# A change to a kernel

A Trainium2 kernel in Tile. Each change is traced through the code before it is run; then its result is given, and at the end why.

## The inputs

From the reference program:

~~~python
D_MODEL = 1024
BATCH = 1
SEQ = 512
DEPTH = 1
CHUNK = 64
D_BRANCH = D_MODEL // 2
D_CONV = D_BRANCH
CONV_WIDTH = 3
D_RWKV = D_BRANCH
RWKV_HEAD_DIM = 64
RWKV_HEADS = D_RWKV // RWKV_HEAD_DIM
DECAY_LORA = 64
AICL_LORA = 64
GATE_LORA = 128
MEM_LEN = 256
MEM_HEADS = 4
D_MEM = D_BRANCH
MEM_HEAD_DIM = D_MEM // MEM_HEADS
N_BRANCH = 3
D_IN_PROJ = 3 * D_CONV + 3 * D_RWKV + D_MEM
N_GROUPS = 8
EXPERTS_PER_GROUP = 8
N_EXPERTS = N_GROUPS * EXPERTS_PER_GROUP
TOP_K = 2
D_EXPERT = 512
ROUTE_BLOCK = 128
NORM_EPS = 1e-6
GN_EPS = 64e-5
kernel_name = "hybrid_conv_rwkv7_memxattn_hmoe_block"
~~~

The reference program's inputs, by name, type and shape:

~~~text
x: float32 [1, 512, 1024]
mem: float32 [1, 256, 1024]
g_mix: float32 [1, 1024]
g_mem: float32 [1, 1024]
w_in: float32 [1, 1024, 3584]
conv_w: float32 [1, 512, 3]
mu_rkv: float32 [1, 3, 512]
mu_wag: float32 [1, 3, 1024]
w_lora1: float32 [1, 1024, 64]
w_lora2: float32 [1, 64, 512]
w0: float32 [1, 512]
a_lora1: float32 [1, 1024, 64]
a_lora2: float32 [1, 64, 512]
a0: float32 [1, 512]
g_lora1: float32 [1, 1024, 128]
g_lora2: float32 [1, 128, 512]
k_k: float32 [1, 512]
k_a: float32 [1, 512]
r_k: float32 [1, 8, 64]
ln_x_w: float32 [1, 512]
ln_x_b: float32 [1, 512]
w_kv_mem: float32 [1, 1024, 1024]
w_branch: float32 [1, 3, 512, 1024]
w_gate: float32 [1, 1024, 3072]
b_gate: float32 [1, 3072]
w_o: float32 [1, 1024, 1024]
g_ffn: float32 [1, 1024]
w_router_group: float32 [1, 1024, 8]
b_router_group: float32 [1, 8]
w_router_expert: float32 [1, 1024, 64]
b_router_expert: float32 [1, 64]
w_exp_gate: float32 [1, 64, 1024, 512]
w_exp_up: float32 [1, 64, 1024, 512]
w_exp_down: float32 [1, 64, 512, 1024]
g_final: float32 [1024]
~~~

## The kernel

This version passes the check below. Parts that the changes do not touch are left out, as marked.

~~~python
from contextlib import ExitStack
from itertools import chain, islice
import concourse.bass as bass
import concourse.tile as tile
from concourse import mybir
from concourse._compat import with_exitstack
F32 = mybir.dt.float32
F32R = mybir.dt.float32r
I32 = mybir.dt.int32
U32 = mybir.dt.uint32
AF = mybir.ActivationFunctionType
OP = mybir.AluOpType
AX = mybir.AxisListType
BF = mybir.dt.bfloat16
PSUM = bass.MemoryType.PSUM
T, D, MEM = 512, 1024, 256
NT, ND = T // 128, D // 128
HD, C, NC = 64, 64, 8
DEC = 0.6065306597126334
EPS, GN_EPS = 1e-6, 64e-5
def _spans(widths):
    out, o = {}, 0
    for n, w in widths:
        out[n] = (o, o + w)
        o += w
    return out, o
_COLS = [("g_mix", 8), ("g_mem", 8), ("mu_wag", 24), ("conv_w", 12), ("mu_rkv", 12), ("w0", 4),
         ("a0", 4), ("k_k", 4), ("k_a", 4), ("r_k", 4), ("b_gate", 24), ("g_ffn", 8)]
PV, NPV = _spans(_COLS)
_CC = [("bones", 128), ("mask_e", 128), ("mask_o", 128), ("strict", 64), ("id2", 64)]
CC, NCC = _spans(_CC)
_RC = [("iota", 128), ("tri", 128), ("e64", 64), ("b16", 16)]
RC, NRC = _spans(_RC)
NG, NO = 32, 16
CAP = 64
EV, OD = slice(0, 64), slice(64, 128)
@with_exitstack
def block_kernel(ctx, tc, I, out, dbg=None):
    nc = tc.nc
    const = ctx.enter_context(tc.tile_pool(name="const", bufs=1))
    ident = const.tile([128, 128], F32, name="ident")
    sr = const.tile([128, 1], F32, name="sr")
    one = const.tile([128, 1], F32, name="one")
    nc.vector.memset(one, 1.0)
    nc.scalar.activation(sr, one, AF.Sqrt)
    def par(name, i=0, n=None):
        a, b = PV[name]
        return pv[:, a + i:(b if n is None else a + i + n)]
    def f(ap):
        return ap.bitcast(F32)
    cnt = [0]
    psum = ctx.enter_context(tc.tile_pool(name="psum", bufs=1, space=PSUM))
    pro = ctx.enter_context(ExitStack())
    keep = pro.enter_context(tc.tile_pool(name="keep", bufs=1))
    wpool = {"f": pro.enter_context(tc.tile_pool(name="wf", bufs=2))}
    def split(hi, lo, src):
        nc.scalar.activation(hi, src, AF.Copy)
        nc.vector.tensor_tensor(lo, src, f(hi), op=OP.subtract)
    def split_w(src, shape, tag="f"):
        n = 3 if tag == "f" else 2
        wh = wpool[tag].tile([128] + shape, F32R, name="wh", bufs=n)
        wl = wpool[tag].tile([128] + shape, F32R, name="wl", bufs=n)
        nc.scalar.activation(wh, src, AF.Copy)
        cnt[0] += 1
        eng = nc.gpsimd if cnt[0] % 3 else nc.vector
        eng.tensor_tensor(wl, src, f(wh), op=OP.subtract)
        return wh, wl
    def mm3(ps, wh, wl, xh, xl, nk, first=True, last=True, skip=False):
        for k in range(nk):
            for i, (w, x) in enumerate(((wh, xh), (wh, xl), (wl, xh))):
                nc.tensor.matmul(ps, w(k), x(k), start=first and k == 0 and i == 0,
                                 stop=last and k == nk - 1 and i == 2, skip_group_check=skip)
    def dense_t(ps, t, xh, xl, nk=8, tag="f", first=True, last=True, skip=False):
        for k0 in range(0, nk, 4):
            wh, wl = split_w(t[:, k0:k0 + 4], [4, 128], tag)
            mm3(ps, lambda k: wh[:, k], lambda k: wl[:, k], lambda k: xh(k0 + k), lambda k: xl(k0 + k), 4,
                first=first and k0 == 0, last=last and k0 + 4 == nk, skip=skip)
    def fetch(src, nk=8, tag="f"):
        ts = []
        for k0 in range(0, nk, 4):
            ts.append(wpool[tag].tile([128, 4, 128], F32, name="wsrc", bufs=4))
            nc.sync.dma_start(ts[-1], src[:, k0:k0 + 4])
        return ts
    def dense(ps, src, xh, xl, nk=8, tag="f", first=True, ts=None):
        for k0 in range(0, nk, 4):
            t = ts[k0 // 4] if ts else fetch(src[:, k0:k0 + 4], 4, tag)[0]
            dense_t(ps, t, lambda k: xh(k0 + k), lambda k: xl(k0 + k), 4, tag, first and k0 == 0, k0 + 4 == nk, not first)
    def acc_r(nm="pr", n=T):
        return psum.tile([128, n], F32, name=nm, bufs=2)
    pv = keep.tile([128, NPV], F32, name="pv")
    z = [keep.tile([128, T], F32, name=f"z{m}") for m in range(ND)]
    keep2 = pro.enter_context(ExitStack())
    yk = keep2.enter_context(tc.tile_pool(name="yk", bufs=1))
    yr = [yk.tile([128, T], F32, name=f"yr{k}") for k in range(4)]
    hpool = pro.enter_context(ExitStack())
    wpool["r"] = hpool.enter_context(tc.tile_pool(name="wr", bufs=2))
    big = hpool.enter_context(tc.tile_pool(name="big", bufs=1))
    hh = big.tile([128, ND, T], F32R, name="hh")
    hl = big.tile([128, ND, T], F32R, name="hl")
    H1 = lambda k: hh[:, k]
    H2 = lambda k: hl[:, k]
    def rows(xs, src, *ts):
        for t in ts:
            nc.sync.dma_start(xs[:, t], src[t * 128:(t + 1) * 128])
    def norm_t(pool, xs, n, g, th, tl):
        ss = pool.tile([128, n], F32, name="ss")
        for t in range(n):
            junk = pool.tile([128, D], F32, name="junk")
# ... lines 109 to 112 left out
            nc.scalar.activation(s, s, AF.Sqrt)
            nc.vector.tensor_scalar(xs[:, t], xs[:, t], s, None, op0=OP.mult)
        nk = 4 // n
        for k0 in range(0, ND, nk):
            ps = psum.tile([128, nk, n, 128], F32, name="pr" if k0 // nk % 2 else "pt", bufs=2)
# ... lines 118 to 124 left out
    rw = hpool.enter_context(tc.tile_pool(name="rw", bufs=1))
    cst = rw.tile([128, NCC], F32, name="cst")
    bones, mask_e, mask_o, strict, id2 = (cst[:, CC[n][0]:CC[n][1]] for n, _ in _CC)
    fil = hpool.enter_context(tc.tile_pool(name="fil", bufs=1))
    hpv = rw.tile([128, NPV], F32, name="hpv")
    def half(name, i):
        a = PV[name][0] + i
        return hpv[:, a:a + 1]
    def kept(nm, o, n=4, dt=F32R):
        return [keep.tile([128, T], dt, name=f"{nm}{k}", tag=f"y{o + k}") for k in range(n)]
    ymh, yml = kept("ymh", 0), kept("yml", 4)
    with ExitStack() as attn:
        kv = attn.enter_context(tc.tile_pool(name="kv", bufs=1))
        km = kv.tile([128, 2, 4, MEM], F32R, name="km")
        vm = kv.tile([128, 2, 2, 512], F32R, name="vm")
        with tc.tile_pool(name="xin", bufs=1) as xin, tc.tile_pool(name="mem", bufs=1) as mp:
            mh = mp.tile([128, ND, MEM], F32R, name="mh")
            ml = mp.tile([128, ND, MEM], F32R, name="ml")
            xm = mp.tile([128, 2, D], F32, name="xm")
            xs = xin.tile([128, NT, D], F32, name="xs")
# ... lines 145 to 153 left out
            for h in range(4):
                ps = acc_r("pr", MEM)
                dense(ps, I["w_k"][h], lambda k: mh[:, k], lambda k: ml[:, k], tag="r",
                      ts=wk[h] if h < 2 else None)
                split(km[:, 0, h], km[:, 1, h], ps)
            norm_t(xin, xs, NT, "g_mix", hh, hl)
            pvs = [psum.tile([128, T], F32, name=nm) for nm in ("pc", "pco")]
            for k in range(ND):
                wv = wpool["r"].tile([128, 512], F32, name="wv", tag="wsrc", bufs=4)
                nc.sync.dma_start(wv, I["w_v"][k * 128:(k + 1) * 128])
                wh, wl = split_w(wv, [512], "r")
                for m in range(2):
                    ms = slice(m * 128, (m + 1) * 128)
                    nc.tensor.matmul(pvs[m], mh[:, k, ms], wh, start=k == 0, stop=False)
                    nc.tensor.matmul(pvs[m], mh[:, k, ms], wl, start=False, stop=False)
# ... lines 169 to 171 left out
        at = attn.enter_context(tc.tile_pool(name="att", bufs=1))
        sc = 128.0 ** -0.5
        ah = at
        for h in range(4):
            q = ah.tile([128, 2, T], F32R, name="q", bufs=2)
# ... lines 177 to 179 left out
            P = ah.tile([128, NT, MEM], F32, name="P", bufs=2)
            st = ah.tile([128, 2, NT], F32, name="st", bufs=2)
            for t2 in range(2):
                ps = psum.tile([128, 2, MEM], F32, name="pt", bufs=2)
                for i in range(2):
                    ts = slice((2 * t2 + i) * 128, (2 * t2 + i + 1) * 128)
                    mm3(ps[:, i], lambda k: q[:, 0, ts], lambda k: q[:, 1, ts],
                        lambda k: km[:, 0, h], lambda k: km[:, 1, h], 1)
                s = st[:, :, 2 * t2:2 * t2 + 2]
                nc.vector.tensor_reduce(s[:, 0], ps, axis=AX.X, op=OP.max)
                nc.vector.tensor_scalar(s[:, 0], s[:, 0], -sc, None, op0=OP.mult)
                for i in range(2):
                    nc.scalar.activation(P[:, 2 * t2 + i], ps[:, i], AF.Exp, scale=sc, bias=s[:, 0, i:i + 1],
                                         accum_out=s[:, 1, i:i + 1])
                nc.vector.reciprocal(s[:, 1], s[:, 1])
                for i in range(2):
                    nc.vector.tensor_scalar(P[:, 2 * t2 + i], P[:, 2 * t2 + i], s[:, 1, i:i + 1], None, op0=OP.mult)
            PT = ah.tile([128, 2, 2, T], F32R, name="PT")
            for m in range(2):
# ... lines 199 to 202 left out
            ps = acc_r("pr")
            hs = slice(h * 128, (h + 1) * 128)
            mm3(ps, lambda k: vm[:, 0, k, hs], lambda k: vm[:, 1, k, hs], lambda k: PT[:, 0, k], lambda k: PT[:, 1, k], 2)
            split(ymh[h], yml[h], ps)
    nc.vector.tensor_scalar(hpv, pv, 0.5, None, op0=OP.mult)
    nc.scalar.dma_start(cst, I["cst"])
    tw = rw.tile([128, T], F32, name="tw")
    sgt = rw.tile([128, T], F32, name="sgt")
    w2 = rw.tile([128, 2, 512], F32, name="w2")
# ... lines 212 to 214 left out
    with tc.tile_pool(name="lora", bufs=1) as lo:
        w1 = lo.tile([128, 8, 256], F32, name="w1")
        for nm, c0, n in (("w_lora1", 0, 64), ("a_lora1", 64, 64), ("g_lora1", 128, 128)):
            nc.sync.dma_start(w1[:, :, c0:c0 + n], I[nm].rearrange("(k p) c -> p k c", p=128))
        wq = lo.tile([128, 8, 256], F32, name="wq")
# ... lines 220 to 223 left out
        nc.vector.tensor_tensor(w1, w1, wq, op=OP.subtract)
        for i in range(2):
            cs = slice(i * 128, (i + 1) * 128)
            ps = acc_r()
            dense_t(ps, wq[:, :, cs], H1, H2, tag="r")
            qs = lo.tile([128, 1 + T], F32, name="qs", bufs=2)
# ... lines 230 to 233 left out
            if i == 0:
                nc.vector.tensor_tensor(tw, ps, qs[:, 0:T], op=OP.add)
                nc.scalar.activation(tw[0:64], tw[0:64], AF.Tanh)
            else:
                nc.vector.tensor_tensor(sgt, ps, qs[:, 0:T], op=OP.add)
                nc.scalar.activation(sgt, sgt, AF.Tanh, scale=0.5)
                nc.vector.tensor_scalar(sgt, sgt, 0.5, 0.5, op0=OP.mult, op1=OP.add)
    omu = rw.tile([128, 12], F32, name="omu")
    nc.vector.tensor_scalar(omu, par("mu_rkv"), -1.0, 1.0, op0=OP.mult, op1=OP.add)
    lnw = rw.tile([128, 4, HD], F32, name="lnw")
    lnb = rw.tile([128, 4, HD], F32, name="lnb")
    for nm, t in (("ln_x_w", lnw), ("ln_x_b", lnb)):
        v = I[nm].rearrange("o (q e j c) -> o q e j c", q=2, e=2, j=2)
        for e, rows in ((1, EV), (0, OD)):
            nc.scalar.dma_start(t[rows].rearrange("p (q j) c -> p q j c", q=2),
                                v[:, :, e].to_broadcast([64, 2, 2, HD]))
    def rwkv_pass(rp, ps_):
        AR = rp.tile([128, 2, NC, 4, C], F32, name="AR")
        E2 = rp.tile([128, 2, 2, NC, 128], F32, name="E2")
        U = rp.tile([128, 2, NC, C], F32, name="U", tag="uy")
        V = rp.tile([128, 2, 64 + T + 64], F32, name="V")
        bon = rp.tile([128, 2, NC], F32, name="bon")
        nc.vector.memset(V[:, :, 0:64], 0.0)
        nc.vector.memset(V[:, :, 64 + T:], 0.0)
        for j in range(2):
            p = 2 * ps_ + j
            def two(nm):
                t = rp.tile([128, 2, T], F32, name=nm, tag="b4", bufs=4)
                return t[:, 0], t[:, 1]
            r, kx = two("rk")
            for i, dst in ((1, kx), (0, r), (2, V[:, j, 64:64 + T])):
                ps = acc_r()
                dense(ps, I["w_in"][12 + 4 * i + p], H1, H2, tag="r")
                sh = rp.tile([128, 1 + T], F32, name="sh")
# ... lines 268 to 271 left out
            sa = rp.tile([128, 2, T], F32, name="sa", tag="b4", bufs=4)
            sg, ai = sa[:, 0], sa[:, 1]
            twh = rp.tile([128, 2, T], F32R, name="twh", tag="BK")
# ... lines 275 to 284 left out
            for c in range(NC):
                cs = slice(c * C, c * C + C)
                nc.vector.tensor_tensor_scan(cum[:, cs], one.to_broadcast([128, C]), sg[:, cs], 0.0, OP.mult, OP.add)
            nc.scalar.activation(WI, cum, AF.Exp, scale=-DEC)
# ... lines 289 to 291 left out
            WE, IW = sg, cum
# ... lines 293 to 295 left out
            nc.tensor.matmul(ps, bones, sq, start=True, stop=True)
            nc.vector.tensor_scalar(sq, ps, 1e-24, None, op0=OP.max)
            nc.vector.reciprocal(sq, sq)
            nc.scalar.activation(sq, sq, AF.Sqrt)
# ... lines 300 to 304 left out
            pb = psum.tile([128, NC], F32, name="pr", bufs=2)
# ... lines 306 to 310 left out
            BK = rp.tile([128, NC, 2, C], F32, name="BK", tag="BK")
            def ch(t, rows):
                return t[rows].rearrange("p (c t) -> p c t", t=C)
            for rows, sa, sd, sr, sb, sk in ((EV, 0, 1, 2, 0, 1), (OD, 3, 2, 1, 1, 0)):
                nc.vector.scalar_tensor_tensor(AR[rows, j, :, sa], ch(kk, rows), -1.0, ch(WE, rows),
# ... lines 316 to 321 left out
            for c2 in range(NC // 2):
                cc = slice(2 * c2, 2 * c2 + 2)
                pts = [psum.tile([128, 2, 256], F32, name="pt", bufs=2) for e in range(2)]
                for i in range(2):
# ... lines 326 to 337 left out
        NB = 2 * NC
        Uf = U.rearrange("p j c t -> p (j c) t")
        Ub = rp.tile([128, 32, 32], F32, name="Ub", tag="b4", bufs=4)
        Xb = rp.tile([128, 32, 32], F32, name="Xb", tag="b4", bufs=4)
        for b in range(4):
            rows = slice(32 * b, 32 * b + 32)
            o = (b % 2) * 32
            src = Uf[rows, :, o:o + 32].rearrange("s c t -> s t c")
# ... lines 346 to 349 left out
        for s in range(31):
            n = 31 - s
            tmp = rp.tile([128, 256], F32, name="tmp")
# ... lines 353 to 356 left out
        X1 = rp.tile([128, 32, 32], F32, name="X1", tag="b4", bufs=4)
        XT = Ub
        Xt = rp.tile([128, NB, C], F32, name="Xt")
        nc.vector.transpose(XT.rearrange("p a b -> p (a b)"), Xb.rearrange("p a b -> p (a b)"))
        nc.vector.transpose(X1.rearrange("p a b -> p (a b)"), Xb.rearrange("p t k -> p k t"))
        for b in range(4):
            rows = slice(32 * b, 32 * b + 32)
            o = (b % 2) * 32
            nc.scalar.activation(Xt[rows, :, o:o + 32], XT[rows, :, 0:NB].rearrange("k t c -> k c t"), AF.Copy)
            if b % 2:
                nc.gpsimd.memset(Xt[rows, :, 0:32], 0.0)
        W2 = rp.tile([128, NB, 32], F32, name="W2", tag="b4", bufs=4)
        for e in range(2):
            r0, r1 = slice(64 * e, 64 * e + 32), slice(64 * e + 32, 64 * e + 64)
            pw = psum.tile([128, NB, 32], F32, name="pr", bufs=2)
            for c in range(NB):
                nc.tensor.matmul(pw[r1, c], Uf[r0, c, 32:64], X1[r0, :, c], start=True, stop=True)
            nc.scalar.activation(W2[r1], pw[r1], AF.Copy)
            pw = psum.tile([128, NB, 32], F32, name="pr", bufs=2)
# ... lines 376 to 378 left out
        Y = rp.tile([128, NC, 2, HD], F32, name="Y", tag="uy")
        bv = rp.tile([128, NC, 2, HD], F32, name="bv", tag="b4", bufs=4)
        RV = {}
        def window(w):
            pw = psum.tile([128, 2, 128], F32, name="pr", bufs=2)
            for j in range(2):
                nc.tensor.transpose(pw[:, j], V[:, j, 64 + w * C:64 + w * C + 128], ident)
            if w < NC - 1:
                RV[w + 1] = rp.tile([128, 2, 2, 2, HD], F32, name="RV", bufs=3)
                nc.scalar.activation(RV[w + 1][OD, :, 0], pw[OD, :, 0:64].unsqueeze(2).to_broadcast([64, 2, 2, HD]), AF.Copy)
            if w >= 0:
                nc.scalar.activation(RV[w][EV, :, 1], pw[EV, :, 64:128].unsqueeze(2).to_broadcast([64, 2, 2, HD]), AF.Copy)
                for rows, e in ((EV, 1), (OD, 0)):
                    nc.gpsimd.tensor_tensor(bv[rows, w], RV[w][rows, :, e, 0],
                                            bon[rows, :, w:w + 1].to_broadcast([64, 2, HD]), op=OP.mult)
        window(-1)
        window(0)
        for c in range(NC):
            R = RV[c]
            pch = psum.tile([128, 3, 2, 64], F32, name="pc")
            pco = psum.tile([128, 2, 64], F32, name="pco")
            RH = rp.tile([128, 2, HD], F32, name="RH")
            HE = ((0, EV, OD), (1, OD, EV))
            for e, rows, krows in HE:
                kr = slice(0, 128) if c else krows
                for j in range(2):
                    nc.tensor.matmul(pch[rows, 0, j], AR[kr, j, c, 3 * e], R[kr, j, e, 0], start=True, stop=True)
# ... lines 406 to 413 left out
            for e, rows, _ in HE:
                for j in range(2):
                    o = pco[:, j] if e else pch[:, 2, j]
                    nc.tensor.matmul(o, E2[:, j, e, c], R[:, j, e, 1], start=True, stop=c == 0)
                    if c:
# ... lines 419 to 425 left out
        st = rp.tile([128, 2, NC, 2], F32, name="st")
        Yq = rp.tile([128, NC, 2, HD], F32, name="Yq", tag="b4", bufs=4)
        bc = lambda a: a.unsqueeze(3).to_broadcast([128, NC, 2, HD])
        nc.vector.tensor_reduce(st[:, 0], Y, axis=AX.X, op=OP.add)
        nc.vector.tensor_scalar(st[:, 1], st[:, 0], 1.0 / HD, None, op0=OP.mult)
        nc.vector.tensor_tensor(Y, Y, bc(st[:, 1]), op=OP.subtract)
        nc.scalar.activation(Yq, Y, AF.Square)
# ... lines 433 to 442 left out
        sgh = rp.tile([128, 2, T], F32R, name="sgh", tag="BK")
        split(sgh[:, 0], sgh[:, 1], sgt)
        g2h, g2l = split_w(w2[:, 1, ps_ * 256:ps_ * 256 + 256], [256], "r")
        for i in range(2):
            m = 2 * ps_ + i
            ps = acc_r()
            ms = slice(i * 128, i * 128 + 128)
            mm3(ps, lambda k: g2h[:, ms], lambda k: g2l[:, ms], lambda k: sgh[:, 0], lambda k: sgh[:, 1], 1)
            nc.scalar.activation(yr[m], ps, AF.Copy)
        for hf in range(2):
            ps = psum.tile([128, 4, 2, C], F32, name="pr", bufs=2)
# ... lines 454 to 459 left out
    with tc.tile_pool(name="rp", bufs=1) as rp:
        rwkv_pass(rp, 0)
        rwkv_pass(rp, 1)
    def gate(n, m, dst):
        ps = acc_r("pf")
        dense(ps, I["w_gate"][8 * n + m], H1, H2)
        nc.scalar.activation(dst, ps, AF.Tanh, scale=0.5, bias=half("b_gate", 8 * n + m))
    def proj(n, m, yh, yl, g, first, eng=nc.gpsimd):
        ps = acc_r("pf")
        dense(ps, I["w_branch"][8 * n + m], lambda k: yh[k], lambda k: yl[k], 4)
        nc.vector.scalar_tensor_tensor(g, g, 1.0, ps, op0=OP.add, op1=OP.mult)
        if not first:
            eng.tensor_tensor(z[m], z[m], g, op=OP.add)
# ... lines 473 to 477 left out
    for ct in range(4):
        ps = acc_r("pf")
        dense(ps, I["w_in"][4 + ct], H1, H2)
        cu = fil.tile([128, T + 2], F32, name="cu")
# ... lines 482 to 486 left out
        cv = fil.tile([128, T], F32, name="cv")
        nc.vector.tensor_scalar(cv, cu[:, 0:T], par("conv_w", ct, 1), None, op0=OP.mult)
        for i in (1, 2):
            nc.vector.scalar_tensor_tensor(cv, cu[:, i:i + T], par("conv_w", 4 * i + ct, 1), cv,
# ... lines 491 to 495 left out
    for m in range(ND):
        g = fil.tile([128, T], F32, name="g", bufs=2)
# ... lines 498 to 503 left out
    late = ctx.enter_context(tc.tile_pool(name="late", bufs=1, side="right"))
    nb = late.tile([128, 65], I32, name="nb")
    gft = late.tile([128, 8], F32, name="gft")
    nc.scalar.dma_start(gft, I["g_ffn"].rearrange("o (p k) -> p (o k)", p=128))
    rc = late.tile([128, NRC], F32, name="rc")
    nc.scalar.dma_start(rc, I["rc"])
    iota, tri, e64, b16 = (rc[:, RC[n][0]:RC[n][1]] for n, _ in _RC)
    rb = late.tile([128, 72], F32, name="rb")
    nc.scalar.dma_start(rb, I["b_r"].to_broadcast([128, 72]))
    identb = late.tile([128, 128], BF, name="identb")
    nc.vector.tensor_copy(identb, ident)
    nov = late.tile([128, NO + 1], I32, name="nov")
    sl = late.tile([128, 2, NT], F32, name="sl")
    vals = late.tile([128, 2, NT, 6], BF, name="vals")
    RING = (6, 2, 1)
    ring = [ctx.enter_context(tc.tile_pool(name="ringa", bufs=1, side="right"))]
    nload = [0]
    ready = []
    def slot(shape):
        i = nload[0] % sum(RING)
        nload[0] += 1
        return ring[0 if i < RING[0] else 1 if i < RING[0] + RING[1] else 2].tile(shape, F32, name=f"w{i}")
    def wload(src, parts=1):
        w = slot([128, 4096])
        n = 4096 // parts
        ready.append(w)
        for i in range(parts):
            nc.sync.dma_start(w[:, i * n:i * n + n], src[:, i * n:i * n + n])
            yield
    def w_in_p(w, e):
        return w[e].rearrange("(p k) c -> p (k c)", p=128)
    def group_loads(g, parts=1):
        for n in ("w_exp_gate", "w_exp_up", "w_exp_down"):
            ld = [wload(w_in_p(I[n], 2 * g + a), parts) for a in range(2)]
            yield from zip(*ld) if g == NG - 1 else chain(*ld)
    def ahead(n):
        for _ in range(n):
            next(first)
    first = chain(group_loads(0, 4), group_loads(1, 4))
    yrl = [late.tile([128, T], F32R, name="yrl0", tag="acc")]
    zl = [late.tile([128, T], F32R, name="zl0", tag="l2")]
    yrh, zh = [], []
    yp = ExitStack()
    ypool = yp.enter_context(tc.tile_pool(name="yp", bufs=1))
    for k in range(4):
        if k:
            yrl.append(yk.tile([128, T], F32R, name=f"yrl{k}", tag=f"yr{k - 1}"))
        yrh.append(ypool.tile([128, T], F32R, name=f"yrh{k}"))
        split(yrh[k], yrl[k], yr[k])
    for m in range(ND):
        proj(1, m, yrh, yrl, G1[m], False, nc.vector)
        if m:
            zl.append(keep.tile([128, T], F32R, name=f"zl{m}", tag=f"z{m - 1}"))
        zh += kept("zh", m, 1)
        nc.scalar.activation(zh[m], z[m], AF.Copy, scale=0.5)
        nc.vector.scalar_tensor_tensor(zl[m], z[m], 0.5, f(zh[m]), op0=OP.mult, op1=OP.subtract)
        ahead(1)
    yp.close()
    keep2.close()
    acc = late.tile([128, NT, D], F32, name="acc", tag="acc")
    xb = ctx.enter_context(tc.tile_pool(name="xb", bufs=1, side="right"))
    xb = [xb.tile([128, NT, ND, 128], BF, name=f"xb{i}") for i in range(3)]
    tp = pro.enter_context(tc.tile_pool(name="tp", bufs=2))
    wr = tp.tile([128, ND, 72], F32, name="wr", bufs=1)
    nc.scalar.dma_start(wr, I["w_r"])
    nc.vector.tensor_tensor(wr, wr, par("g_ffn").unsqueeze(2).to_broadcast([128, ND, 72]), op=OP.mult)
    sqs = tp.tile([128, T], F32, name="sqs", bufs=1)
    lg = psum.tile([128, NT, 80], F32, name="lg", tag="pc")
    for m in range(ND):
        xs = wpool["f"].tile([128, NT, 128], F32, name="xs", tag="wsrc", bufs=4)
        nc.sync.dma_start(xs, I["x"].rearrange("(t p) d -> p t d", p=128)[:, :, m * 128:m * 128 + 128])
        ps = acc_r("pf")
        for t in range(NT):
            nc.tensor.matmul(ps[:, t * 128:(t + 1) * 128], xs[:, t], ident, is_transpose=True,
                             start=t == 0, stop=False, skip_group_check=True)
        dense(ps, I["w_o"][m], lambda k: zh[k], lambda k: zl[k], first=False)
        ahead(2)
        x2t = tp.tile([128, T], F32, name="x2t")
        nc.scalar.activation(x2t, ps, AF.Copy)
        sq = sqs if m == 0 else tp.tile([128, T], F32, name="sq")
        nc.scalar.activation(sq, ps, AF.Square)
        if m == 1:
            sr = tp.tile([128, 1], F32, name="sr", bufs=1)
            nc.scalar.activation(sr, sq[:, 0:1], AF.Sqrt)
        for t in range(NT):
            nc.tensor.matmul(lg[:, t, 0:72], x2t[:, t * 128:(t + 1) * 128], wr[:, m], start=m == 0 and t == 0,
                             stop=False, skip_group_check=True)
        if 0 < m < ND - 1:
            nc.gpsimd.tensor_tensor(sqs, sqs, sq, op=OP.add)
        if m >= ND - 2:
            s = sqs if m == ND - 2 else sq
            for t in range(NT):
                nc.tensor.matmul(lg[:, t, 72:73], s[:, t * 128:(t + 1) * 128], one, start=False,
                                 stop=m == ND - 1 and t == NT - 1, skip_group_check=True)
        pt = acc_r("pr")
        for t in range(NT):
            nc.tensor.transpose(pt[:, t * 128:(t + 1) * 128], x2t[:, t * 128:(t + 1) * 128], ident)
        nc.scalar.activation(acc[:, :, m * 128:m * 128 + 128], pt.rearrange("p (t c) -> p t c", t=NT), AF.Copy)
        ptv = pt.rearrange("p (t q k) -> p t k q", t=NT, k=ND)
        xv = [x[:, :, :, 16 * m:16 * m + 16] for x in xb]
        d = tp.tile([128, NT, ND, 16], F32, name="d", bufs=1)
        nc.scalar.activation(xv[0], ptv, AF.Copy)
        nc.vector.tensor_tensor(d, ptv, xv[0], op=OP.subtract)
        nc.scalar.activation(xv[1], d, AF.Copy)
        nc.gpsimd.tensor_tensor(xv[2], d, xv[1], op=OP.subtract)
    pro.close()
    mo = ctx.enter_context(tc.tile_pool(name="mo", bufs=1))
    lat = ExitStack()
    lp = lat.enter_context(tc.tile_pool(name="lat", bufs=1))
    ring.append(ctx.enter_context(tc.tile_pool(name="ringb", bufs=1, side="right")))
    ahead(4)
    V = nc.vector
    rs = lp.tile([128, NT], F32, name="rs")
    V.tensor_scalar(rs, lg[:, :, 72], 1.0 / D, EPS, op0=OP.mult, op1=OP.add)
    V.reciprocal(rs, rs)
    nc.scalar.activation(rs, rs, AF.Sqrt)
    L = lp.tile([128, NT, 72], F32, name="L")
    for t in range(NT):
        V.scalar_tensor_tensor(L[:, t], lg[:, t, 0:72], rs[:, t:t + 1], rb, op0=OP.mult, op1=OP.add)
    def small(nm, *shape, dt=F32):
        return lp.tile([128] + list(shape), dt, name=nm)
    def last(a, n):
        return a.unsqueeze(len(a.shape)).to_broadcast(list(a.shape) + [n])
    def top(nm, x, n):
        v = small(nm + "v", NT, 8)
        i = small(nm + "i", NT, 8, dt=U32)
        for t in range(NT):
            V.max(v[:, t], x[:, t, 0:n])
        for t in range(NT):
            V.max_index(i[:, t], v[:, t], x[:, t, 0:n])
        return v, i
    eight = iota[:, 0:8].unsqueeze(1).to_broadcast([128, NT, 8])
    gv, gi = top("g", L, 8)
    off = small("off", NT, 8)
    V.tensor_tensor(off, eight, gi[:, :, 0:1].to_broadcast([128, NT, 8]), op=OP.not_equal)
    E = small("E", NT, 64)
    V.scalar_tensor_tensor(E.rearrange("p t (g e) -> p t g e", e=8), last(off, 8), -3.0e38,
                           L[:, :, 8:72].rearrange("p t (g e) -> p t g e", e=8), op0=OP.mult, op1=OP.add)
    ev, ei = top("e", E, 64)
    O = small("O", 2, NT, 64, dt=BF)
    for i in range(2):
        V.tensor_tensor(O[:, i], iota[:, 0:64].unsqueeze(1).to_broadcast([128, NT, 64]),
                        ei[:, :, i:i + 1].to_broadcast([128, NT, 64]), op=OP.is_equal)
    A = small("A", NT, 64, dt=BF)
    V.tensor_tensor(A, O[:, 0], O[:, 1], op=OP.add)
    trib = small("trib", 128, dt=BF)
    nc.gpsimd.tensor_copy(trib, tri)
    oneb = small("oneb", 128, dt=BF)
    nc.gpsimd.memset(oneb, 1.0)
    pos = psum.tile([128, NT + 1, 64], F32, name="pos", tag="pco")
    for t in (NT, 0, 1, 2, 3):
        for u in range(min(t + 1, NT)):
            nc.tensor.matmul(pos[:, t], trib if u == t else oneb, A[:, u], start=u == 0, stop=u == min(t, NT - 1))
    comb = small("comb", 2, NT)
    eg = small("eg", NT, 8)
    V.tensor_tensor(eg, L[:, :, 0:8], gv[:, :, 0:1].to_broadcast([128, NT, 8]), op=OP.subtract)
    nc.scalar.activation(eg, eg, AF.Exp)
    p2 = small("p2", NT)
    V.tensor_tensor(p2, ev[:, :, 1], ev[:, :, 0], op=OP.subtract)
    nc.scalar.activation(p2, p2, AF.Exp)
    sg_ = small("sgs", NT)
    V.tensor_reduce(sg_, eg, axis=AX.X, op=OP.add)
    V.scalar_tensor_tensor(comb[:, 0], p2, 1.0, sg_, op0=OP.add, op1=OP.mult)
    V.reciprocal(comb[:, 0], comb[:, 0])
    V.tensor_tensor(comb[:, 1], comb[:, 0], p2, op=OP.mult)
    d = small("d", 2, NT, 2)
    V.tensor_copy(d[:, :, :, 0], comb)
    V.tensor_copy(d[:, :, :, 1], rs.unsqueeze(1).to_broadcast([128, 2, NT]))
    vv = vals.rearrange("p i t (c j) -> p i t c j", j=3)
    for j in range(3):
        V.tensor_copy(vv[:, :, :, :, j], d)
        if j < 2:
            V.tensor_tensor(d, d, vv[:, :, :, :, j], op=OP.subtract)
    ci = small("ci", 64, dt=I32)
    nc.gpsimd.memset(nb[:, 0:1], 0)
    m64 = small("m64", 1)
    nc.gpsimd.memset(m64, -float(CAP))
    ge = small("ge", 64)
    V.tensor_scalar(ci, pos[:, NT], float(127 - CAP), None, op0=OP.add)
    V.tensor_scalar(nb[:, 1:], ci, -128, None, op0=OP.bitwise_and)
    V.tensor_tensor_scan(ge, m64.to_broadcast([128, 64]), nb[:, 0:64], float(NG * 128), OP.add, OP.add)
    pe = small("pe", NT, 64)
    V.tensor_tensor(pe, pos[:, 0:NT], e64.unsqueeze(1).to_broadcast([128, NT, 64]), op=OP.add)
    sv = small("sv", NT, 64)
    V.scalar_tensor_tensor(sv, pos[:, 0:NT], float(CAP), ge.unsqueeze(1).to_broadcast([128, NT, 64]),
                           op0=OP.is_ge, op1=OP.mult)
    V.tensor_tensor(sv, sv, pe, op=OP.add)
    Os = mo.tile([128, 2, NT, 64], F32, name="Os", tag="ht")
    V.tensor_tensor(Os, O, sv.unsqueeze(1).to_broadcast([128, 2, NT, 64]), op=OP.mult)
    V.tensor_reduce(sl, Os, axis=AX.X, op=OP.add)
    lat.close()
    ring.append(ctx.enter_context(tc.tile_pool(name="ringc", bufs=1)))
    oe = late.tile([128, 2, NT, 128], BF, name="oe", tag="l2")
    iotab = iota.unsqueeze(1).to_broadcast([128, NT, 128])
    def select(at, base):
        oT = mo.tile([128, NT, 128], BF, name="oT", bufs=2)
        sg = mo.tile([128, 2, NT], F32, name="sg", bufs=2)
        V.tensor_scalar(sg, at, base, None, op0=OP.subtract)
        for i in range(2):
            V.tensor_tensor(oe[:, i], iotab, last(sg[:, i], 128), op=OP.is_equal)
        V.tensor_tensor(oT, oe[:, 0], oe[:, 1], op=OP.add)
        xgt = mo.tile([128, ND, 128], F32, name="xgt")
        for k4 in range(0, ND, 4):
            ps = psum.tile([128, 4, 128], F32, name="pt", bufs=2)
            for k in range(4):
                for t in range(NT):
                    for j, x in enumerate(xb):
                        nc.tensor.matmul(ps[:, k], x[:, t, k4 + k], oT[:, t], start=t == 0 and j == 0,
                                         stop=t == NT - 1 and j == 2)
            V.tensor_tensor(xgt[:, k4:k4 + 4], ps, last(gft[:, k4:k4 + 4], 128), op=OP.mult)
        ps = psum.tile([128, 6], F32, name="pf", bufs=2)
        for i in range(2):
            for t in range(NT):
                nc.tensor.matmul(ps, oe[:, i, t], vals[:, i, t], start=i == 0 and t == 0, stop=i == 1 and t == NT - 1)
        wr = mo.tile([128, 2], F32, name="wr", bufs=2)
        V.tensor_reduce(wr, ps.rearrange("p (c j) -> p c j", j=3), axis=AX.X, op=OP.add)
        oh = mo.tile([128, T], F32R, name="oh", bufs=2)
        ps = acc_r("pf")
        for t in range(NT):
            nc.tensor.matmul(ps[:, t * 128:(t + 1) * 128], oT[:, t], identb, start=True, stop=True)
        nc.scalar.activation(oh, ps, AF.Copy)
        return xgt, wr[:, 0:1], wr[:, 1:2], oh
    def norm(t, gfin):
        o = slot([128, D])
        s = mo.tile([128, 1], F32, name="s", bufs=4)
        nc.scalar.activation(o, acc[:, t], AF.Square, accum_out=s)
        nc.vector.tensor_scalar(s, s, 1.0 / D, EPS, op0=OP.mult, op1=OP.add)
        nc.vector.reciprocal(s, s)
        nc.scalar.activation(s, s, AF.Sqrt)
        if t < 1:
            nc.scalar.activation(o, acc[:, t], AF.Copy, scale=s)
            nc.gpsimd.tensor_tensor(o, o, gfin, op=OP.mult)
        for n in range(2):
            cs = slice(n * 512, n * 512 + 512)
            if t >= 1:
                nc.vector.scalar_tensor_tensor(o[:, cs], acc[:, t, cs], s, gfin[:, cs], op0=OP.mult, op1=OP.mult)
            nc.sync.dma_start(out[t * 128:(t + 1) * 128, cs], o[:, cs])
    def mlp(sel, wg, wu, wd, rows, gfin=None):
        xgt, wcol, rcol, oh = sel
        pg, pu = (psum.tile([128, 512], F32, name=nm) for nm in ("pc", "pco"))
        for ps, w in ((pg, wg), (pu, wu)):
            for k in range(8):
                for a, r in enumerate(rows):
                    nc.tensor.matmul(ps[r], xgt[:, k, r], w[a][:, k * 512:(k + 1) * 512],
                                     start=k == 0, stop=k == 7, skip_group_check=True)
        hid = mo.tile([128, 512], F32, name="hid")
        nc.scalar.activation(hid, pg, AF.Silu, scale=rcol)
        nc.vector.scalar_tensor_tensor(hid, pu, rcol, hid, op0=OP.mult, op1=OP.mult)
        ht = mo.tile([128, 4, 128], F32, name="ht")
        ps = psum.tile([128, 4, 128], F32, name="pt", bufs=2)
        for k in range(4):
            nc.tensor.transpose(ps[:, k], hid.rearrange("s (p k) -> s k p", k=4)[:, k], ident)
        nc.scalar.activation(ht, ps, AF.Copy)
        if gfin is not None:
            sr = mo.tile([128, 1], F32, name="sr")
            nc.scalar.activation(sr, hid[:, 0:1], AF.Square)
            nc.scalar.activation(sr, sr, AF.Sqrt)
        py = [psum.tile([128, 512], F32, name="pr", bufs=2) for n in range(2)]
        for k in range(4):
            for a, r in enumerate(rows):
                for n in range(2):
                    nc.tensor.matmul(py[n][r], ht[:, k, r], wd[a][:, k * 1024 + n * 512:k * 1024 + n * 512 + 512],
                                     start=k == 0, stop=k == 3, skip_group_check=True)
        for n in range(2):
            yh = mo.tile([128, 512], F32R, name="yh")
            yl = mo.tile([128, 512], F32R, name="yl")
            nc.scalar.activation(yh, py[n], AF.Copy, scale=wcol)
            nc.vector.scalar_tensor_tensor(yl, py[n], wcol, f(yh), op0=OP.mult, op1=OP.subtract)
            for t in range(NT):
                pm = acc_r("pf")
                nc.tensor.matmul(pm, oh[:, t * 128:(t + 1) * 128], yh, start=True, stop=False)
                nc.tensor.matmul(pm, oh[:, t * 128:(t + 1) * 128], yl, start=False, stop=True)
                a = acc[:, t, n * 512:(n + 1) * 512]
                nc.vector.tensor_tensor(a, a, pm, op=OP.add)
                if gfin is not None and n == 1:
                    norm(t, gfin)
    def overflow():
        n_over = nc.values_load(nov[0:1, NO:NO + 1], min_val=0, max_val=NO)
        at = mo.tile([128, 2, NT], F32, name="at")
        V.tensor_scalar(at, sl, 128.0 * NG, None, op0=OP.subtract)
        with tc.For_i(0, n_over, 1):
            e = nc.values_load(nov[0:1, 0:1], engines=[mybir.EngineType.SP], min_val=0, max_val=63)
            for n in ("w_exp_gate", "w_exp_up", "w_exp_down"):
                for _ in wload(I[n][bass.ds(e, 1)].rearrange("o (p k) c -> p (o k c)", p=128)):
                    pass
            mlp(select(at, 0.0), *[[w] for w in ready[6:]], (slice(0, 128),))
            del ready[6:]
            nload[0] -= 3
            V.tensor_scalar(at, at, 128.0, None, op0=OP.subtract)
            sh = mo.tile([128, NO], I32, name="sh")
            V.tensor_copy(sh[:, 0:NO - 1], nov[:, 1:NO])
            V.tensor_copy(nov[:, 0:NO - 1], sh[:, 0:NO - 1])
    HALF = (slice(0, 64), slice(64, 128))
    for g in range(NG):
        loads = () if g == 0 else first if g == 1 else group_loads(g, 4 if g == NG - 1 else 1)
        if g == NG // 2:
            for _ in loads:
                pass
            overflow()
        for _ in loads:
            pass
        if g == NG - 1:
            gfin = slot([128, D])
            nc.sync.dma_start(gfin, I["g_final"].unsqueeze(0).to_broadcast([128, D]))
        w, ready[:6] = ready[:6], []
        mlp(select(sl, 128.0 * g), w[0:2], w[2:4], w[4:6], HALF, gfin if g == NG - 1 else None)
        if g == 0:
            bs = mo.tile([128, 65], F32, name="bs", tag="oh", bufs=2)
            nof = mo.tile([128, NO + 1], F32, name="nof")
            V.tensor_tensor_scan(bs, one.to_broadcast([128, 65]), nb, 0.0, OP.mult, OP.add)
            V.tensor_scalar(bs, bs, 1.0 / 128, None, op0=OP.mult)
            for h in range(0, NO, 8):
                be = mo.tile([128, 8, 64], F32, name="be", tag="yl")
                V.tensor_tensor(be, bs[:, 1:65].unsqueeze(1).to_broadcast([128, 8, 64]), last(b16[:, h:h + 8], 64), op=OP.is_le)
                V.tensor_reduce(nof[:, h:h + 8], be, axis=AX.X, op=OP.add)
            V.tensor_scalar(nof[:, 0:NO], nof[:, 0:NO], 63.0, None, op0=OP.min)
            V.tensor_copy(nof[:, NO:NO + 1], bs[:, 64:65])
            V.tensor_copy(nov, nof)
def _tiles(w):
    import numpy as np
    k, n = w.shape[0] // 128, w.shape[1] // 128
    return np.ascontiguousarray(w.reshape(k, 128, n, 128).transpose(2, 1, 0, 3))
def _pack(inp):
    import numpy as np
    def nat(v):
        return v.reshape(-1, 128).T
    def pair(v):
        return v.reshape(-1, 2, 2, 2, 64).transpose(0, 1, 3, 2, 4).reshape(-1, 128).T
    cols = {
        "g_mix": nat(inp["g_mix"]), "g_mem": nat(inp["g_mem"]), "mu_wag": nat(inp["mu_wag"]),
        "conv_w": nat(inp["conv_w"].reshape(512, 3).T), "mu_rkv": pair(inp["mu_rkv"].reshape(3, 512)),
        "b_gate": nat(inp["b_gate"]), "g_ffn": nat(inp["g_ffn"]),
    }
    for n in ("w0", "a0", "k_k", "k_a", "r_k"):
        cols[n] = pair(inp[n].reshape(1, 512))
    return np.ascontiguousarray(np.concatenate([cols[n] for n, _ in _COLS], axis=1))
def _consts():
    import numpy as np
    p = np.arange(128)
    t = np.arange(64)
    s = (p % 64)[:, None]
    incl = (s <= t).astype(np.float32)
    one = np.ones((128, 64), np.float32)
    rows = {
        "iota": p, "e64": 64 * t, "b16": np.arange(16),
    }
    c = {n: np.broadcast_to(v.astype(np.float32), (128, len(v))) for n, v in rows.items()}
    c["tri"] = (p[:, None] < p[None]).astype(np.float32)
    c |= {
        "bones": ((p // 64)[:, None] == (p // 64)[None]).astype(np.float32),
        "mask_e": np.concatenate([one, incl], 1),
        "mask_o": np.concatenate([incl, one], 1),
        "strict": (s < t).astype(np.float32),
        "id2": (s == t).astype(np.float32),
    }
    return [np.ascontiguousarray(np.concatenate([c[n] for n, _ in cols], axis=1)) for cols in (_CC, _RC)]
_WHOLE = ("x", "mem", "w_lora1", "w_lora2", "a_lora1", "a_lora2", "g_lora1", "g_lora2", "ln_x_w", "ln_x_b", "g_ffn",
          "w_exp_gate", "w_exp_up", "w_exp_down")
def host_arrays(inputs):
    import numpy as np
    a = {n: np.asarray(v) for n, v in inputs.items()}
    r = {"pv": _pack(a)}
    r["cst"], r["rc"] = _consts()
    r["ident"] = np.eye(128, dtype=np.float32)
    w = a["w_in"][0]
    rkv = w[:, 1536:3072].reshape(1024, 3, 2, 2, 2, 64).transpose(0, 1, 2, 4, 3, 5).reshape(1024, 1536)
    r["w_in"] = _tiles(np.concatenate([w[:, :1536], rkv, w[:, 3072:]], axis=1))
    r["w_gate"] = _tiles(a["w_gate"][0])
    r["w_branch"] = np.concatenate([_tiles(b) for b in a["w_branch"][0]], axis=0)
    r["w_o"] = _tiles(a["w_o"][0])
    r["w_k"] = _tiles(a["w_kv_mem"][0][:, :512])
    r["w_v"] = np.ascontiguousarray(a["w_kv_mem"][0][:, 512:])
    for n in _WHOLE:
        r[n] = np.ascontiguousarray(a[n] if n in ("ln_x_w", "ln_x_b", "g_ffn") else a[n][0])
    r["w_r"] = np.ascontiguousarray(
        np.concatenate([a["w_router_group"][0], a["w_router_expert"][0]], axis=1).reshape(8, 128, 72).transpose(1, 0, 2))
    r["b_r"] = np.concatenate([a["b_router_group"], a["b_router_expert"]], axis=1)
    r["g_final"] = a["g_final"]
    return r
def kernel(**inputs):
    import concourse.bacc as bacc
    from concourse.bass_utils import run_bass_kernel_spmd
    nc = bacc.Bacc("TRN2", target_bir_lowering=False, num_devices=1)
    arrays, aps = {}, {}
    for n, a in host_arrays(inputs).items():
        arrays[f"in_{n}_dram"] = a
        aps[n] = nc.dram_tensor(f"in_{n}_dram", a.shape, mybir.dt.from_np(a.dtype), kind="ExternalInput").ap()
    out = nc.dram_tensor("out_0_dram", (1, T, D), F32, kind="ExternalOutput").ap()
    with tile.TileContext(nc) as tc:
        block_kernel(tc, aps, out[0])
    r = run_bass_kernel_spmd(nc, [arrays], core_ids=[0])
    return r.results[0]["out_0_dram"]
~~~

## The check

Each version is built for the chip and then run in the instruction-level simulator with its race detector on. The run must end, and the outputs must be finite and agree with the reference within bounds. A version can fail by a data race, a semaphore race, a deadlock, NaN or inf, wrong values, a read of memory that it has not written, or a refusal by the build. The simulator fills memory that was never written with NaN and refuses most reads of bytes that still belong to an earlier tile. Tile gives a tile its slot at its first write; tiles of one tag take their slots in the order in which the code first writes them, while other ready work may be reordered; a deadlock over slots is found when the kernel is built.

## Change 1, to the kernel above

~~~diff
--- before.py
+++ after.py
@@ -711,6 +711,8 @@
                         nc.tensor.matmul(ps[:, k], x[:, t, k4 + k], oT[:, t], start=t == 0 and j == 0,
                                          stop=t == NT - 1 and j == 2)
             V.tensor_tensor(xgt[:, k4:k4 + 4], ps, last(gft[:, k4:k4 + 4], 128), op=OP.mult)
+            if k4 == 0:
+                yield
         ps = psum.tile([128, 6], F32, name="pf", bufs=2)
         for i in range(2):
             for t in range(NT):
@@ -722,7 +724,7 @@
         for t in range(NT):
             nc.tensor.matmul(ps[:, t * 128:(t + 1) * 128], oT[:, t], identb, start=True, stop=True)
         nc.scalar.activation(oh, ps, AF.Copy)
-        return xgt, wr[:, 0:1], wr[:, 1:2], oh
+        yield xgt, wr[:, 0:1], wr[:, 1:2], oh
     def norm(t, gfin):
         o = slot([128, D])
         s = mo.tile([128, 1], F32, name="s", bufs=4)
@@ -738,7 +740,7 @@
             if t >= 1:
                 nc.vector.scalar_tensor_tensor(o[:, cs], acc[:, t, cs], s, gfin[:, cs], op0=OP.mult, op1=OP.mult)
             nc.sync.dma_start(out[t * 128:(t + 1) * 128, cs], o[:, cs])
-    def mlp(sel, wg, wu, wd, rows, gfin=None):
+    def mlp(sel, wg, wu, wd, rows, gfin=None, ahead=iter(())):
         xgt, wcol, rcol, oh = sel
         pg, pu = (psum.tile([128, 512], F32, name=nm) for nm in ("pc", "pco"))
         for ps, w in ((pg, wg), (pu, wu)):
@@ -746,6 +748,7 @@
                 for a, r in enumerate(rows):
                     nc.tensor.matmul(ps[r], xgt[:, k, r], w[a][:, k * 512:(k + 1) * 512],
                                      start=k == 0, stop=k == 7, skip_group_check=True)
+        next(ahead, None)
         hid = mo.tile([128, 512], F32, name="hid")
         nc.scalar.activation(hid, pg, AF.Silu, scale=rcol)
         nc.vector.scalar_tensor_tensor(hid, pu, rcol, hid, op0=OP.mult, op1=OP.mult)
@@ -754,6 +757,7 @@
         for k in range(4):
             nc.tensor.transpose(ps[:, k], hid.rearrange("s (p k) -> s k p", k=4)[:, k], ident)
         nc.scalar.activation(ht, ps, AF.Copy)
+        sel = next(ahead, None)
         if gfin is not None:
             sr = mo.tile([128, 1], F32, name="sr")
             nc.scalar.activation(sr, hid[:, 0:1], AF.Square)
@@ -777,6 +781,7 @@
                 nc.vector.tensor_tensor(a, a, pm, op=OP.add)
                 if gfin is not None and n == 1:
                     norm(t, gfin)
+        return sel
     def overflow():
         n_over = nc.values_load(nov[0:1, NO:NO + 1], min_val=0, max_val=NO)
         at = mo.tile([128, 2, NT], F32, name="at")
@@ -786,7 +791,7 @@
             for n in ("w_exp_gate", "w_exp_up", "w_exp_down"):
                 for _ in wload(I[n][bass.ds(e, 1)].rearrange("o (p k) c -> p (o k c)", p=128)):
                     pass
-            mlp(select(at, 0.0), *[[w] for w in ready[6:]], (slice(0, 128),))
+            mlp(list(select(at, 0.0))[1], *[[w] for w in ready[6:]], (slice(0, 128),))
             del ready[6:]
             nload[0] -= 3
             V.tensor_scalar(at, at, 128.0, None, op0=OP.subtract)
@@ -794,6 +799,7 @@
             V.tensor_copy(sh[:, 0:NO - 1], nov[:, 1:NO])
             V.tensor_copy(nov[:, 0:NO - 1], sh[:, 0:NO - 1])
     HALF = (slice(0, 64), slice(64, 128))
+    sel = list(select(sl, 0.0))[1]
     for g in range(NG):
         loads = () if g == 0 else first if g == 1 else group_loads(g, 4 if g == NG - 1 else 1)
         if g == NG // 2:
@@ -806,7 +812,8 @@
             gfin = slot([128, D])
             nc.sync.dma_start(gfin, I["g_final"].unsqueeze(0).to_broadcast([128, D]))
         w, ready[:6] = ready[:6], []
-        mlp(select(sl, 128.0 * g), w[0:2], w[2:4], w[4:6], HALF, gfin if g == NG - 1 else None)
+        sel = mlp(sel, w[0:2], w[2:4], w[4:6], HALF, gfin if g == NG - 1 else None,
+                  select(sl, 128.0 * (g + 1)) if g < NG - 1 else iter(()))
         if g == 0:
             bs = mo.tile([128, 65], F32, name="bs", tag="oh", bufs=2)
             nof = mo.tile([128, NO + 1], F32, name="nof")
~~~

### Trace

1. Hunks in order.
   - `select` gains a bare `yield` after its first `xgt` half (k4 == 0) and yields its tuple instead of returning it, so it becomes a generator. Buffers: `oT`, `sg`, `oe`, `xgt`, `wr`, `oh`; PSUM tags `pt`, `pf`.
   - `mlp` gains `ahead=iter(())`. It calls `next(ahead, None)` after the gate/up matmuls (tags `pc`, `pco`), and again after `ht`, storing that result in `sel`. It returns `sel`.
   - `overflow` takes `list(select(at, 0.0))[1]`.
   - `sel = list(select(sl, 0.0))[1]` runs before the group loop.
   - The group loop passes `sel` and a generator for g + 1, and an empty iterator at g = 31.

2. Python values. `list(select(...))` runs the body to its end and gives `[None, tuple]`, so index 1 is the tuple. In `mlp`, the first `next` runs `oT`, `sg`, `oe` and `xgt[:, 0:4]`. The second runs `xgt[:, 4:8]`, `wr`, `oh` and delivers the tuple. The default iterator is one shared object, but it is always empty, so `next` gives None each time. The parameter `ahead` hides the outer function `ahead` only inside `mlp`, which never needed that function. At the entry to group g, `sel` was built with base 128·g: 0 before the loop, then 128·(g + 1) from trip g. The indices agree.

3. Does the first half of the next selection overwrite `xgt` too early? `xgt = mo.tile([128, ND, 128], F32, name="xgt")` sits in `mo`, made with `bufs=1`, so there is one slot. In trip 0, `xgt_0` is filled before the loop. Its only readers are `nc.tensor.matmul(ps[r], xgt[:, k, r], ...)`, 8 × 2 for `pg` and as many for `pu`. `next(ahead, None)` stands after all 32, so `xgt_1`'s first write on VectorE waits for those matmuls, and none of them depends on it. The slot turns over cleanly between adjacent trips.

4. PSUM under the new interleaving. Tag `pt` has two buffers. The order is half one of `select`, the `hid` transposes, then half two of `select`. Each is consumed by the VectorE multiply or the ScalarE copy printed directly after its matmuls, so the third takes a buffer whose reader does not depend on it. For `pf`, the 6-column tile and the `oh` tile are both read inside `select`, before the scatter's `pm` tiles start. `pg` and `pu` stay in `pc` and `pco` across the first half, and `select` uses neither tag. Accumulation groups are whole within each tile; a `yield` falls between groups, never inside one. No bank is shared.

5. Tiles now held across a selection. `wr` has bufs=2: in trip g, `wr_g` (read as `wcol` after the second `next`) and `wr_{g+1}` are live, which fills both slots. `oh` has bufs=2, with the same pair live. At g = 0, `bs` also uses tag `oh`, after `mlp` 0. The live set is then `oh_1` and `bs`, since `oh_0` was last read in `mlp` 0's scatter. In trip 1, `oh_2` needs a slot while `oh_1` is still wanted by the later scatter. Is one free? `bs` has its last read in `V.tensor_copy(nof[:, NO:NO + 1], bs[:, 64:65])`, before trip 1, and slots come from a free pool, so `oh_2` can take that one. `oT` and `sg` are read only inside `select`.

6. `oe` is one tile in `late`, rewritten by each `select`. Its readers are the `oT` add and the 6-column matmuls, all inside the same generator run. In `mlp` g, no other `select` comes between the two halves, so the second half reads its own `oe`.

7. Trip g = 16 is the irregular one. `if g == NG // 2:` calls `overflow()` before `mlp(sel, ...)`. What is live at that point? `sel` came out of `mlp` 15, which built `select(sl, 2048.0)`. `xgt_16` has therefore been fully written, and its readers are the 32 gate/up matmuls of `mlp` 16, which come after `overflow()`.

8. Inside `overflow`, `with tc.For_i(0, n_over, 1):` traces its body once whatever `n_over` turns out to be. That body runs `select(at, 0.0)`, which asks for `xgt_ov` under the same default tag with one slot. Its first write is `V.tensor_tensor(xgt[:, k4:k4 + 4], ps, ...)`.
   - That write needs `xgt_16` released.
   - Release of `xgt_16` needs `mlp` 16's gate and up matmuls.
   - Those matmuls stand after the loop, whose end cannot be reached before its body has issued.
   
   Could the matmuls move ahead of the loop as other ready work? Their outputs use tags `pc` and `pco`, one buffer each, which the loop's own `mlp` writes first in code order. `pg_16` must therefore follow `pg_ov`, whose matmuls read `xgt_ov`. The circle is closed by the PSUM tag order: `xgt_ov` → `xgt_16` release → `pg_16` → `pg_ov` → `xgt_ov`.

9. Does the former code share this state? There, `select(sl, 2048.0)` ran after `overflow()`, as an argument of `mlp` 16. `xgt_15` was finished before the loop, leaving the slot empty when `xgt_ov` came. The change alone carries a live `xgt` into the loop. For the other carried tiles: `oh_16` plus `oh_ov` is two of two, and `wr_16` plus `wr_ov` is two of two, so `xgt` is the only one that runs short.

10. Remaining places. Space: no tile was enlarged and no tag or buffer added. Operands: the instructions of `select` are the same as before, only moved. Trip 31 gets an empty iterator; its `sel` becomes None after unpacking and is not used again. The pre-loop `select` reads `sl`, `xb`, `vals`, `gft` and `identb`, all written earlier. The weight ring is unaffected, because `select` takes no `slot`.

11. Weighing. Steps 3 to 6 leave the ordinary trips sound. Steps 7 and 8 give a circular slot wait on the single `xgt` buffer, independent of data and certain on every schedule, which the build should meet while allocating slots at the overflow loop. No numeric fault comes before it, since nothing has run. The forecast is a deadlock found at build time.

Verdict before the run: it deadlocks (chance of passing: 4 in 100).

### Result

The version deadlocked.

~~~text
DeadlockException: Deadlock detected!
Tile xgt_9767 (needed by I-9733, BassTileLoopBlock from kernel.py::789) is waiting for a slot of tag 'xgt' (without tag= or offset=, a tile's tag is its name) of pool 'mo' (bufs=1); all of that tag's slots are held by xgt_9518.
Tile w6_10201 (needed by I-10202, InstDMACopy from kernel.py::531) is waiting for a slot of tag 'w6' (without tag= or offset=, a tile's tag is its name) of pool 'ringb' (bufs=1); all of that tag's slots are held by w6_9705.
Tile w7_10203 (needed by I-10204, InstDMACopy from kernel.py::531) is waiting for a slot of tag 'w7' (without tag= or offset=, a tile's tag is its name) of pool 'ringb' (bufs=1); all of that tag's slots are held by w7_9707.
Tile w8_10205 (needed by I-10206, InstDMACopy from kernel.py::531) is waiting for a slot of tag 'w8' (without tag= or offset=, a tile's tag is its name) of pool 'ringc' (bufs=1); all of that tag's slots are held by w8_9709.
Tile w0_10434 (needed by I-10435, InstDMACopy from kernel.py::531) is waiting for a slot of tag 'w0' (without tag= or offset=, a tile's tag is its name) of pool 'ringa' (bufs=1); all of that tag's slots are held by w0_9711.
Tile w1_10436 (needed by I-10437, InstDMACopy from kernel.py::531) is waiting for a slot of tag 'w1' (without tag= or offset=, a tile's tag is its name) of pool 'ringa' (bufs=1); all of that tag's slots are held by w1_9713.
Tile w2_10438 (needed by I-10439, InstDMACopy from kernel.py::531) is waiting for a slot of tag 'w2' (without tag= or offset=, a tile's tag is its name) of pool 'ringa' (bufs=1); all of that tag's slots are held by w2_9715.
If the tiles on a line above must be live at the same time, raise bufs= for their tag or give some of them another tag.
  line 899, in kernel: with tile.TileContext(nc) as tc:
~~~

## Trying a fix

Steps 7 and 8 found it: xgt_9767, needed by the loop block, waits for the one `xgt` slot held by xgt_9518, carried for group 16. The w0 to w2 and w6 to w8 waits follow. The repair must build that selection after `overflow()`; this needs no extra buffer.

~~~diff
--- before.py
+++ after.py
@@ -807,4 +807,5 @@
                 pass
             overflow()
+            sel = list(select(sl, 128.0 * g))[1]
         for _ in loads:
             pass
@@ -814,5 +815,5 @@
         w, ready[:6] = ready[:6], []
         sel = mlp(sel, w[0:2], w[2:4], w[4:6], HALF, gfin if g == NG - 1 else None,
-                  select(sl, 128.0 * (g + 1)) if g < NG - 1 else iter(()))
+                  select(sl, 128.0 * (g + 1)) if g not in (NG // 2 - 1, NG - 1) else iter(()))
         if g == 0:
             bs = mo.tile([128, 65], F32, name="bs", tag="oh", bufs=2)
~~~

Trip 15 now selects nothing ahead, so its matmuls free `xgt` before the loop, and group 16 is selected after it with base 2048. The other trips keep the split selection. No space is added. The remaining risk is a second fault hidden by the deadlock, such as the order of `oh` and `bs` in trip 0 or the two `pt` buffers; both appear to turn over, so a pass is likely. Chance of passing: 91 in 100.

The patched version passed the check.

The pass confirms that selecting group 16 after `overflow()` breaks the circle, and that the forecast's doubts over `oh`, `bs` and `pt` raised no fault in the simulator; the patched version was not run on a chip. The patch cures the fault. It gives up the selection ahead in trip 15, one of 31, and keeps 30. The text before the run says that the repair must build that selection after `overflow()`, which is too strict. A second `xgt` buffer would be another place to mend, but its 4096 bytes per partition do not fit beside the other tiles as they stand, and it was not tested.

## Why change 1 failed

The rule is that of Tile's slots: a tile keeps its slot until its last use, read or write. With `bufs=1`, code that needs the same tag and stands between that tile's write and its last reader must wait for that reader, and this deadlocks when the reader cannot be issued first. Here the readers are the matmuls of `mlp` 16, which stand after the loop and cannot be moved ahead of it. The original kernel was protected because `select` was an argument of `mlp`, evaluated after `overflow()`, so no `xgt` was alive across the loop.

On a chip. The build stops while the instructions are being ordered, so no program exists and nothing reaches a chip.

The trace in hindsight. Steps 7 to 9 decided it. Step 8's link through `pc` follows from the order of first writes, but the message names no PSUM tile. Step 9's count for `oh` and `wr`, two of two each, fits the message, which lists neither. Step 10 said that the weight ring is unaffected: its addressing is, and the ring waits listed are downstream of the `xgt` wait. The patched version still interleaves the selections of 30 trips, so the doubts of steps 3 to 6 are settled for the simulator.

To carry over. When a change computes the next iteration's tiles early, find every trip where other code that uses the same tags, here a runtime loop, stands between producer and consumer. Count the slots of each carried tag there, and where they run short ask whether the consumer can be issued before that code.
